# A change to a kernel

A Trainium2 kernel in raw Bass for eight cores. Each change is traced through the code before it is run; then its result is given, and at the end why.

## The inputs

From the reference program:

~~~python
D_MODEL = 1024
BATCH = 8
SEQ = 2048
DEPTH = 2
DEC_BATCH = 128
DEC_SEQ = 1
PAST_LEN = 16384
PAGE_SIZE = 128
N_MIXERS = 2
N_LAYERS_A = (DEPTH + 1) // 2
N_LAYERS_B = DEPTH // 2
D_FF = 2816
CONV_A_WIDTH = 31
CONV_B_WIDTH = 3
RMS_EPS = 1e-6
LN_EPS = 1e-5
FFN_RES_WEIGHT = 0.5
kernel_name = "hybrid_conformer_shortconv_decoder_step"
def setup_inputs(seed: int = 0) -> dict:
    key = jax.random.key(seed)
    ks = iter(jax.random.split(key, 32))
    f32 = jnp.float32
    D = D_MODEL
    def nrm(shape, scale):
        return jax.random.normal(next(ks), shape, f32) * scale
    def gain(shape):
        return 1.0 + 0.02 * jax.random.normal(next(ks), shape, f32)
    return {
        "x_prompt": nrm((BATCH, SEQ, D), 1.0),
        "x_sample": nrm((DEC_BATCH, DEC_SEQ, D), 1.0),
        "state_conv_a": nrm((N_LAYERS_A, DEC_BATCH, CONV_A_WIDTH - 1, D), 1.0),
        "state_conv_b": nrm((N_LAYERS_B, DEC_BATCH, CONV_B_WIDTH - 1, D), 1.0),
        "ffn1_norm": gain((DEPTH, D)),
        "ffn1_w_gate": nrm((DEPTH, D, D_FF), D ** -0.5),
        "ffn1_w_up": nrm((DEPTH, D, D_FF), D ** -0.5),
        "ffn1_w_down": nrm((DEPTH, D_FF, D), D_FF ** -0.5),
        "mix_norm": gain((DEPTH, D)),
        "ffn2_norm": gain((DEPTH, D)),
        "ffn2_w_gate": nrm((DEPTH, D, D_FF), D ** -0.5),
        "ffn2_w_up": nrm((DEPTH, D, D_FF), D ** -0.5),
        "ffn2_w_down": nrm((DEPTH, D_FF, D), D_FF ** -0.5),
        "final_norm": gain((D,)),
        "a_w_pw1": nrm((N_LAYERS_A, D, 2 * D), D ** -0.5),
        "a_b_pw1": nrm((N_LAYERS_A, 2 * D), 0.02),
        "a_w_dw": nrm((N_LAYERS_A, CONV_A_WIDTH, D), CONV_A_WIDTH ** -0.5),
        "a_b_dw": nrm((N_LAYERS_A, D), 0.02),
        "a_ln_g": gain((N_LAYERS_A, D)),
        "a_ln_b": nrm((N_LAYERS_A, D), 0.02),
        "a_w_pw2": nrm((N_LAYERS_A, D, D), D ** -0.5),
        "a_b_pw2": nrm((N_LAYERS_A, D), 0.02),
        "b_w_in": nrm((N_LAYERS_B, D, 3 * D), D ** -0.5),
        "b_w_conv": nrm((N_LAYERS_B, CONV_B_WIDTH, D), CONV_B_WIDTH ** -0.5),
        "b_w_out": nrm((N_LAYERS_B, D, D), D ** -0.5),
    }
~~~

## The kernel

This version passes the check below. Parts that the changes do not touch are left out, as marked.

~~~python
import collections
import contextlib
import numpy as np
import concourse.bass as bass
import concourse.mybir as mybir
from concourse.bass_utils import run_bass_kernel_spmd
F32 = mybir.dt.float32
BF16 = mybir.dt.bfloat16
U8 = mybir.dt.uint8
I16 = mybir.dt.int16
U32 = mybir.dt.uint32
AF = mybir.ActivationFunctionType
# ... lines 13 to 19 left out
TT = SEQ + NSAMP
KC = 8
CA_W = 31
CB_W = 3
TILES = [(0, 412), (412, 412), (824, 412), (1236, 412), (1648, 416)]
NT = len(TILES)
# ... lines 26 to 32 left out
C_MIXN = (16, 24)
# ... lines 34 to 57 left out
HB_W = 2080
O_X = 0
O_XN = O_X + KC * TT * 4
O_HB = O_XN + KC * TT * 2
# ... lines 62 to 65 left out
O_ONES = O_MASK + 64
O_ST = O_ONES + 256
O_RS = O_ST + 4096
O_SQ = O_RS + 4096
O_S = O_SQ + 8192
O_CB = O_S
# ... lines 72 to 83 left out
O_ACCB = max(O_SB + 4096, O_QS + 512)
ARENA = O_ACCB + 1024
class Prog:
# ... lines 87 to 91 left out
    def tick(self, sem, amount):
        self.cnt[sem] = self.cnt.get(sem, 0) + amount
        return (sem, self.cnt[sem])
    def wait(self, eng, tk):
        if tk is None:
            return
        sem, val = tk
        if self.waited[eng].get(sem, 0) >= val:
            return
        self.waited[eng][sem] = val
        self.ops[eng].append(("wait", sem, val))
    def emit(self, eng, fn, waits=(), sem="auto", amount=1):
        for w in waits:
            self.wait(eng, w)
        if sem == "auto":
            sem = "p_" + eng
        tk = None
        if sem is not None:
            tk = self.tick(sem, amount)
        self.ops[eng].append(("op", fn, (sem, amount) if sem is not None else None))
        return tk
def build_program(stop_after=6):
    nc = bass.Bass("TRN2", target_bir_lowering=False)
    P = Prog()
# ... lines 116 to 141 left out
    arena = es.enter_context(nc.sbuf_tensor("arena", [128, ARENA], U8))
    psum = es.enter_context(nc.psum_tensor("ps", [128, 8, 512], F32))
    def view(off, shape, dt):
        isz = 4 if dt in (F32, U32) else 2
        n = int(np.prod(shape))
        v = arena[:, off:off + n * isz].bitcast(dt)
        if len(shape) == 1:
            return v
        if len(shape) == 2:
            return v.rearrange("p (a b) -> p a b", a=shape[0])
        if len(shape) == 3:
            return v.rearrange("p (a b c) -> p a b c", a=shape[0], b=shape[1])
        raise ValueError
    X = view(O_X, [KC, TT], F32)
    XN = view(O_XN, [KC, TT], BF16)
    HB = view(O_HB, [KC, HB_W], BF16)
    WR = view(O_WR, [NSLOT, SLOT_ELEMS], BF16)
    CONST = view(O_CONST, [NCONST], F32)
    ONES = view(O_ONES, [128], BF16)
    ST = view(O_ST, [2, 512], F32)
    RS = view(O_RS, [2, 512], F32)
    SQ = view(O_SQ, [KC, 512], BF16)
# ... lines 164 to 166 left out
    ACCB = view(O_ACCB, [512], BF16)
# ... lines 168 to 179 left out
    SA = view(O_SA, [2, NSAMP, 30], F32)
    SO = view(O_SO, [NSAMP, 30], F32)
# ... lines 182 to 197 left out
    def ccol(c0, n=1):
        return CONST[:, c0:c0 + n]
    class Banks:
# ... lines 201 to 205 left out
        def get(self, n):
            out = []
            for _ in range(n):
                out.append(self.rr)
                self.rr = (self.rr + 1) % self.nrot
            return out
        def stat(self):
            b = 6 + self.srr
            self.srr ^= 1
            return b
        def wait_free(self, b):
            for tk in self.free[b]:
                P.wait("pe", tk)
            self.free[b] = []
        def release(self, b, *tks):
            self.free[b] = [t for t in tks if t is not None]
    PS = Banks()
    def slot_view(slot, shape):
        n = int(np.prod(shape))
        return WR[:, slot, 0:n].rearrange("p (a b) -> p a b", a=shape[0])
    class WRing:
        def __init__(self):
# ... lines 228 to 231 left out
            self.load_tk = {}
            self.cursor = 0
        def plan(self, src, shape, tag):
            self.units.append((src, shape, tag))
        def topup(self):
            while self.next_dma < len(self.units) and self.free_slots:
                v = self.next_dma
# ... lines 239 to 247 stand in the diff
        def acquire(self, tag):
            u = self.cursor
            assert self.units[u][2] == tag, (self.units[u][2], tag)
            self.cursor += 1
            self.topup()
            assert u in self.load_tk, "weight ring exhausted (too many units held)"
            return u, slot_view(self.slot_of[u], self.units[u][1]), self.load_tk[u]
        def release(self, u, tk):
# ... lines 256 to 263 stand in the diff
        return wmat[r0 * 128:(r0 + nrows_chunks) * 128, c0:c0 + width].rearrange("(r p) f -> p r f", p=128)
    def plan_ffn(name, wg, wu, wd):
        for (j0, n) in FFN_GROUPS:
            for jp in range(0, n, 2):
                W.plan(colblock(wg, (j0 + jp) * 128), [KC, 256], name + "g%d" % (j0 + jp))
                W.plan(colblock(wu, (j0 + jp) * 128), [KC, 256], name + "u%d" % (j0 + jp))
            for mp in range(4):
                W.plan(rowblock(wd, j0, n, mp * 256), [n, 256], name + "d%d_%d" % (j0, mp))
    phases = ["ffn1_0", "mixA", "ffn2_0", "ffn1_1", "mixB", "ffn2_1", "final"]
    if stop_after >= 0:
        plan_ffn("f10", w_f1g[0], w_f1u[0], w_f1d[0])
    if stop_after >= 1:
        for cp in range(4):
            W.plan(colblock(w_pw1, cp * 256), [KC, 256], "pw1a%d" % cp)
            W.plan(colblock(w_pw1, 1024 + cp * 256), [KC, 256], "pw1g%d" % cp)
        for mp in range(4):
            W.plan(colblock(w_pw2, mp * 256), [KC, 256], "pw2_%d" % mp)
    if stop_after >= 2:
        plan_ffn("f20", w_f2g[0], w_f2u[0], w_f2d[0])
    if stop_after >= 3:
        plan_ffn("f11", w_f1g[1], w_f1u[1], w_f1d[1])
    if stop_after >= 4:
        for cp in range(4):
            W.plan(colblock(w_bin, 1024 + cp * 256), [KC, 256], "binc%d" % cp)
            W.plan(colblock(w_bin, 2048 + cp * 256), [KC, 256], "binh%d" % cp)
            W.plan(colblock(w_bin, cp * 256), [KC, 256], "binb%d" % cp)
        for mp in range(4):
            W.plan(colblock(w_bout, mp * 256), [KC, 256], "bout%d" % mp)
    if stop_after >= 5:
# ... lines 293 to 299 stand in the diff
    rs_free = [None]
    sq_guard = [None]
    acc_free = [None]
    accb_free = {}
    out_tks = []
    def st_next():
        s = st_rr[0]
        st_rr[0] ^= 1
        return s
# ... lines 309 to 318 stand in the diff
    P.wait("dve", c_tk)
    P.wait("pool", c_tk)
    P.wait("pe", ones_tk)
    class Norm:
        def __init__(self, gcol, final=False):
            self.gcol = gcol
# ... lines 325 to 332 stand in the diff
            self.tail_sq = None
        def sq_chunk(self, ti, m, tk):
            t0, w = TILES[ti]
            split = self.final and ti == NT - 1
            if split and m >= KC - 2:
                a = P.emit("act", (lambda e, m=m, t0=t0, w=w: e.activation(
                    out=HB[:, m, 0:w], in_=X[:, m, t0:t0 + w], func=AF.Square)), waits=[tk])
                self.tail_sq = a
                return
            nr = self.ring.shape[1] - 1
            buf = self.ring[:, 0 if m == 0 else 1 + (m - 1) % nr, :]
            last = m == (KC - 3 if split else KC - 1)
            guard = acc_free[0] if m == 0 else (self.add_tk.get((ti, m - nr)) if m > nr else acc_free[0])
            a = P.emit("act", (lambda e, m=m, t0=t0, w=w, buf=buf: e.activation(
                out=buf[:, 0:w], in_=X[:, m, t0:t0 + w], func=AF.Square)), waits=[tk, guard, sq_free[0], sq_guard[0]])
            self.sq[ti, m] = a
            if m == 0:
                return
            acc = self.ring[:, 0, :]
            accb = self.accb.get(ti, ACCB)
            bfree = accb_free.get(ti in self.accb) if last else None
            self.add_tk[ti, m] = P.emit("pool", (lambda e, w=w, buf=buf, acc=acc, accb=accb, last=last: e.tensor_tensor(
                out=accb[:, 0:w] if last else acc[:, 0:w], in0=acc[:, 0:w], in1=buf[:, 0:w], op=ALU.add)),
                waits=[self.sq[ti, 0], a, self.add_tk.get((ti, m - 1)), bfree])
# ... lines 357 to 392 stand in the diff
            bank, p1 = self.stat.pop(ti)
            a2 = P.emit("act", (lambda e, w=w, bank=bank: e.activation(out=RS[:, 0, 0:w], in_=psum[:, bank, 0:w], func=AF.Ln,
                                                                         scale=1.0 / D, bias=ccol(C_EPS_RMS))),
                        waits=[p1, rs_free[0]])
            P.wait("act", a2)
            self.rs_bank = bank
            self.rs_tk = P.emit("act", (lambda e, w=w, bank=bank: e.activation(
                out=psum[:, bank, 0:w], in_=RS[:, 0, 0:w], func=AF.Exp, scale=-0.5)), waits=[x_tk[ti]])
            rs_free[0] = self.rs_tk
        def apply(self, ti, c):
            t0, w = TILES[ti]
            dst = X if self.final else XN
            d = P.emit("dve", (lambda e, c=c, t0=t0, w=w, dst=dst, gcol=self.gcol, bank=self.rs_bank: e.scalar_tensor_tensor(
                out=dst[:, c, t0:t0 + w], in0=X[:, c, t0:t0 + w], scalar=ccol(gcol + c), in1=psum[:, bank, 0:w],
                op0=ALU.mult, op1=ALU.mult)), waits=[self.rs_tk])
            if self.final and c % 2 == 1:
                out_tks.append(P.emit("sp", (lambda e, c=c, t0=t0, w=w: e.dma_start(
                    out=ydst[:, c - 1:c + 1, t0:t0 + w], in_=X[:, c - 1:c + 1, t0:t0 + w])),
                    waits=[d], sem="out", amount=16))
            if c == KC - 1:
# ... lines 413 to 427 stand in the diff
                nrm.rstd(ti)
            else:
                nrm.apply(ti, c)
                n -= 1
    def need(ti):
        while any(t == ti for (_, t, _) in later):
            pump(1)
    SUM_AT = 3
    NORMAL_ORDER = [(jj, ti) for jj in range(2) for ti in range(NT)]
    FIRST_ORDER = [(0, 0), (0, 1), (1, 0), (1, 1), (0, 2), (1, 2), (0, 3), (1, 3), (0, 4), (1, 4)]
    def tiled_final_stage(emit_item, nxt):
        for ti in range(NT):
            for m in range(KC):
                emit_item(ti, m)
                if nxt is not None:
                    pump(2 if nxt.final else 1)
                    if m == SUM_AT and ti > 0:
# ... lines 445 to 490 stand in the diff
                mm = m % 2
                (b,) = PS.get(1)
                PS.wait_free(b)
                P.wait("pe", h_tk[ti])
                P.wait("pe", lt)
                pk = None
                for jj in range(n):
                    pk = P.emit("pe", (lambda e, jj=jj, mm=mm, t0=t0, w=w, b=b, wdv=wdv, n=n: e.matmul(
                        psum[:, b, 0:w], wdv[:, jj, mm * 128:(mm + 1) * 128], HB[:, jj, t0:t0 + w],
# ... lines 500 to 506 stand in the diff
                last_pe = pk
                if sq is not None:
                    sq.sq_chunk(ti, m, dd)
            if gi < len(FFN_GROUPS) - 1:
                for mp in range(4):
                    ud, wdv, ltd = W.acquire(name + "d%d_%d" % (j0, mp))
                    for mm in range(2):
                        for ti in range(5):
                            down_item(mp * 2 + mm, ti, wdv, ltd)
                    W.release(ud, last_pe)
            else:
                us = [W.acquire(name + "d%d_%d" % (j0, mp)) for mp in range(4)]
                tiled_final_stage(lambda ti, m: down_item(m, ti, us[m // 2][1], us[m // 2][2], nxt), nxt)
# ... lines 520 to 522 left out
    def mixer_a(prev_pe, nxt):
# ... lines 524 to 533 left out
        def relay_store(c, tk):
            vst_free[c % 4] = P.emit("sp", (lambda e, c=c: e.dma_start(
                out=vb[c * 128:(c + 1) * 128, :], in_=VST[:, c % 4, :])), waits=[tk, zp], sem="vs%d" % c, amount=16)
            vb_tk[c] = vst_free[c % 4]
        def relay_load(c):
            vbc = vb[c * 128:(c + 1) * 128, :].rearrange("(g r) (q t) -> q r g t", g=4, q=PH)
            for q in range(PH):
                rl_tk[c] = P.emit("sp", (lambda e, c=c, q=q: e.dma_start(
                    out=V4[32 * q:32 * q + 32, c * 4:c * 4 + 4, VPAD:VW], in_=vbc[q])),
                    waits=[vb_tk[c]], sem="rl%d" % c, amount=16)
# ... lines 544 to 556 left out
        last_pe = None
# ... lines 558 to 561 left out
        def sa_load(c):
            sl = c % 2
            sa_ld[sl] = P.emit("sp", (lambda e, sl=sl, c=c: e.dma_start(
                out=SA[:, sl].rearrange("p s k -> p (s k)"), in_=sA[c * 128:(c + 1) * 128, :])),
                waits=[sa_free[sl]], sem="ld_sa%d" % sl, amount=16)
        def sample_conv(c, vs_tk):
            sl = c % 2
            d0 = P.emit("dve", (lambda e, sl=sl, c=c: e.tensor_tensor(
                out=SO[:, :, :], in0=SA[:, sl], in1=WDW[:, c, 0:30].unsqueeze(1).broadcast_to([128, NSAMP, 30]),
                op=ALU.mult)), waits=[sa_ld[sl], so_free[0]])
# ... lines 572 to 574 left out
            d2 = P.emit("dve", (lambda e, c=c: e.scalar_tensor_tensor(
                out=TB_s, in0=VS[:, c, :], scalar=WDW[:, c, 30:31], in1=TA_s, op0=ALU.mult, op1=ALU.add)), waits=[vs_tk])
            P.wait("dve", d2)
            cs_tk[0] = P.emit("dve", (lambda e, c=c: e.tensor_scalar(
                out=CSB[:, c, :], in0=TB_s, scalar1=ccol(C_BDW + c), scalar2=None, op0=ALU.add)), waits=[])
            a1 = P.emit("act", (lambda e, sl=sl: e.activation(out=SO[:, :, 0:29], in_=SA[:, sl, :, 1:30], func=AF.Copy)),
# ... lines 581 to 583 left out
            o = P.emit("sp", (lambda e, c=c: e.dma_start(out=nas[c * 128:(c + 1) * 128, :],
                                                         in_=SO.rearrange("p s k -> p (s k)"))),
                       waits=[a2], sem="so", amount=16)
            so_free[0] = o
            out_tks.append(o)
# ... lines 589 to 593 left out
            build_taps(i_)
        for cp in range(4):
            ua, wav, lta = W.acquire("pw1a%d" % cp)
            ug, wgv, ltg = W.acquire("pw1g%d" % cp)
            for it_i, (cc, ti) in enumerate(FIRST_ORDER if cp == 0 else NORMAL_ORDER):
                if True:
                    c = cp * 2 + cc
# ... lines 601 to 610 stand in the diff
                    P.wait("pe", ltg)
                    PS.wait_free(bg)
                    for k in range(KC):
                        pk = P.emit("pe", (lambda e, k=k, cc=cc, t0=t0, w=w, bg=bg, wgv=wgv: e.matmul(
                            psum[:, bg, 0:w], wgv[:, k, cc * 128:(cc + 1) * 128], XN[:, k, t0:t0 + w],
                            start=(k == 0), stop=(k == KC - 1))), sem="auto" if k == KC - 1 else None)
                    s = st_next()
                    a = P.emit("act", (lambda e, s=s, w=w, bg=bg, c=c: e.activation(
                        out=ST[:, s, 0:w], in_=psum[:, bg, 0:w], func=AF.Sigmoid, bias=ccol(C_BPW1 + 8 + c), scale=1.0)),
                        waits=[pk, st_free[s]])
                    PS.release(bg, a)
                    wp = w if ti < NT - 1 else LASTP
                    dd = P.emit("dve", (lambda e, s=s, ba=ba, c=c, t0=t0, wp=wp: e.scalar_tensor_tensor(
                        out=VST[:, c % 4, t0:t0 + wp], in0=psum[:, ba, 0:wp], scalar=ccol(C_BPW1 + c), in1=ST[:, s, 0:wp],
                        op0=ALU.add, op1=ALU.mult)), waits=[a, pk, vst_free[c % 4]])
                    if ti > 0:
                        o = ti * PW - 8 - t0
                        v_tk = P.emit("dve", (lambda e, s=s, ba=ba, c=c, o=o, q=ti - 1: e.scalar_tensor_tensor(
                            out=VLAST[:, c, :, q], in0=psum[:, ba, o:o + 8], scalar=ccol(C_BPW1 + c), in1=ST[:, s, o:o + 8],
                            op0=ALU.add, op1=ALU.mult)))
                    if ti == NT - 1:
                        relay_store(c, dd)
                        dd = P.emit("dve", (lambda e, s=s, ba=ba, c=c, wp=wp: e.scalar_tensor_tensor(
                            out=VS[:, c, :], in0=psum[:, ba, wp:wp + NSAMP], scalar=ccol(C_BPW1 + c), in1=ST[:, s, wp:wp + NSAMP],
                            op0=ALU.add, op1=ALU.mult)))
                    elif ti > 0:
                        dd = v_tk
# ... lines 638 to 644 stand in the diff
            W.release(ua, last_pe)
            W.release(ug, last_pe)
        out_tks.append(P.emit("sp", lambda e: e.dma_start(out=nap.rearrange("(c p) k -> p c k", p=128),
                                                         in_=VLAST.rearrange("p c t q -> p c (t q)")[:, :, 2:32]),
                              waits=[v_tk], sem="out", amount=16))
        NITEM = len(items)
        cx_tk = [None] * 5
# ... lines 652 to 665 left out
        def evict(i, b, pk):
# ... lines 667 to 672 left out
            a = P.emit("act", (lambda e, c=c, b=b, i=i: e.activation(
                out=cslot(i), in_=psum[:, b, :], func=AF.Identity, bias=ccol(C_BDW + c), scale=1.0)), waits=w8)
# ... lines 675 to 682 left out
        def stat_mm(i, tk):
# ... lines 684 to 691 left out
            for bk, mv in ((s1b, CBB), (s2b, CQ)):
                for g in range(4):
                    t = P.emit("pe", (lambda e, c=c, r=r, bk=bk, mv=mv, g=g: e.matmul(
                        psum[32 * g:32 * g + 32, bk, :], ONES[:, 0:32], mv[:, r, :],
                        start=(c == 0), stop=(c == KC - 1), tile_position=(0, 32 * g))),
                        sem="auto" if (bk == s2b and g == 3) else None)
            q_free[r] = t
            return t
        def chain_square(w, st_last, banks):
            return P.emit("act", (lambda e, w=w, s1b=banks[0]: e.activation(
                out=MV[:, 0, 0:w], in_=psum[:, s1b, 0:w], func=AF.Square, scale=1.0 / D)), waits=[st_last, mv_free[0]])
        def chain_var(w, a2, banks):
            mv_free[0] = P.emit("dve", (lambda e, w=w, s2b=banks[1]: e.scalar_tensor_tensor(
                out=MV[:, 1, 0:w], in0=psum[:, s2b, 0:w], scalar=1.0 / D, in1=MV[:, 0, 0:w],
                op0=ALU.mult, op1=ALU.subtract)), waits=[a2])
# ... lines 707 to 740 left out
        def sample_mm(tk):
# ... lines 742 to 744 left out
            for bk, mv in zip(banks, (CBB_S, CQ_S)):
                PS.wait_free(bk)
                for c in range(KC):
                    t = P.emit("pe", (lambda e, c=c, bk=bk, mv=mv: e.matmul(
                        psum[:, bk, 0:NSAMP], ONES, mv[:, c, :], start=(c == 0), stop=(c == KC - 1))),
                        sem="auto" if c == KC - 1 else None)
            return banks, t
        def sample_apply(d3, banks):
# ... lines 753 to 755 left out
            z = P.emit("dve", (lambda e, s1b=banks[0]: e.scalar_tensor_tensor(
                out=CSB, in0=psum[:, s1b:s1b + 1, 0:NSAMP].broadcast_to(bc), scalar=-1.0 / D, in1=CSB,
                op0=ALU.mult, op1=ALU.add)), waits=[d3])
# ... lines 759 to 763 left out
            cx_tk[4] = P.emit("act", lambda e: e.activation(out=XN[:, :, SEQ:SEQ + NSAMP], in_=CSB, func=AF.Silu), waits=[z])
        us = [W.acquire("pw2_%d" % mp) for mp in range(4)]
        def pw2_item(ti, m):
            nonlocal last_pe
            t0, w = TILES[ti]
            _, w2v, lt = us[m // 2]
            mm = m % 2
            (b,) = PS.get(1)
            PS.wait_free(b)
            for need in PW2_NEEDS[ti]:
                P.wait("pe", cx_tk[need])
            P.wait("pe", lt)
            pk = None
            for k in range(KC):
                pk = P.emit("pe", (lambda e, k=k, mm=mm, t0=t0, w=w, b=b, w2v=w2v: e.matmul(
                    psum[:, b, 0:w], w2v[:, k, mm * 128:(mm + 1) * 128], XN[:, k, t0:t0 + w],
                    start=(k == 0), stop=(k == KC - 1))), sem="auto" if k == KC - 1 else None)
            last_pe = pk
# ... lines 782 to 788 stand in the diff
                return dd
            return update
        stat_tk = {}
        chain_of = {}
        PS.nrot = 4
        PS.rr = 0
        for sl_ in range(2):
            P.wait("act", st_free[sl_])
        P.wait("act", sq_free[0])
        P.wait("dve", sq_free[0])
# ... lines 799 to 819 left out
        for i, (ti, c) in enumerate(items):
# ... lines 821 to 824 left out
            pk = None
            sl = i % DG_SLOTS
            n = JTAPS[ti]
            for j in range(n):
                for g in range(4):
                    last = (j == n - 1 and g == 3)
                    pk = P.emit("pe", (lambda e, j=j, g=g, c=c, b=b, sl=sl, n=n: e.matmul(
# ... lines 832 to 834 left out
                        sem="auto" if last else None)
            last_pe = pk
# ... lines 837 to 863 left out
        def tail_step(m):
# ... lines 865 to 868 left out
            elif m == 1:
# ... lines 870 to 872 left out
            elif m == 2:
                ln_dve(PH - 1, 2)
            else:
                for c_ in {3: (3,), 4: (4,), 5: (5, 6), 6: (7, 8)}.get(m, ()):
                    ln_dve(PH - 1, c_)
                    ln_act(PH - 1, c_)
        update0()
        sums = {}
# ... lines 881 to 887 stand in the diff
            for m in range(KC):
                pw2_item(ti, m)()
                if nxt is not None:
                    if ti == 1:
                        todo = [(0, c) for c in range(KC)] if m == 0 else []
                    elif ti == 3:
                        todo = [(2 + m // 4, 2 * (m % 4) + j) for j in range(2)]
                    else:
                        todo = [(1 if ti == 2 else ti, m)]
                    for (tt, c) in todo:
                        nxt.sq_chunk(tt, c, x_w[(c, tt)])
# ... lines 899 to 905 left out
        st_free[0] = silu_tk[20]
        st_free[1] = silu_tk[21]
        sq_guard[0] = mv_free[0]
        for (u2, _, _) in us:
# ... lines 910 to 913 left out
    def mixer_b(prev_pe, nxt):
        WCB = CONST[:, C_WCB:C_WCB + KC * CB_W].rearrange("p (c k) -> p c k", c=KC)
        sb_tk = P.emit("sp", lambda e: e.dma_start(out=SBI, in_=sB.rearrange("(c p) s -> p c s", p=128)),
                       waits=[prev_pe], sem="ld_sb", amount=16)
        SBI4 = SBI.rearrange("p c (s k) -> p c s k", k=2)
        SBO4 = SBO.rearrange("p c (s k) -> p c s k", k=2)
        last_pe = None
# ... lines 921 to 927 left out
        TR4 = TR.rearrange("p (q t) -> p q t", q=PH)
        def acquire(kind, cp):
            units[kind, cp] = W.acquire("bin%s%d" % (kind, cp))
        def gemm(kind, c, ti):
            nonlocal last_pe
            t0, w = TILES[ti]
            _, wv, lt = units[kind, c // 2]
# ... lines 935 to 945 stand in the diff
            last_pe = pk
            return bk, pk
        def u_item(c, ti):
            ub = c % 2
            t0, w = TILES[ti]
            wp = w if ti < NT - 1 else LASTP
            bc, pkc = gemm("c", c, ti)
            bh, pkh = gemm("h", c, ti)
            s = st_next()
            a = P.emit("act", (lambda e, s=s, w=w, bc=bc: e.activation(out=ST[:, s, 0:w], in_=psum[:, bc, 0:w], func=AF.Copy)),
                       waits=[pkc, st_free[s]])
            PS.release(bc, a)
            du = P.emit("dve", (lambda e, s=s, ub=ub, bh=bh, t0=t0, wp=wp: e.tensor_tensor(
                out=UR[:, ub, t0:t0 + wp], in0=ST[:, s, 0:wp], in1=psum[:, bh, 0:wp], op=ALU.mult)),
                waits=[a, pkh, u_free[ub]])
            dus = du
            if ti == NT - 1:
                dus = P.emit("dve", (lambda e, s=s, c=c, bh=bh, wp=wp: e.tensor_tensor(
                    out=US[:, c, :], in0=ST[:, s, wp:wp + NSAMP], in1=psum[:, bh, wp:wp + NSAMP], op=ALU.mult)),
# ... lines 965 to 971 stand in the diff
            ub = c % 2
            ubl_tk = P.emit("act", (lambda e, ub=ub, c=c: e.activation(
                out=UBL[:, c, :], in_=UR[:, ub, PW * 3 - 1:SEQ:PW], func=AF.Copy)), waits=[du, sb_tk])
            P.emit("act", (lambda e, c=c: e.activation(out=SBO4[:, c, :, 0], in_=SBI4[:, c, :, 1], func=AF.Copy)),
                   waits=[sb_tk])
            sbo_tk = P.emit("act", (lambda e, c=c: e.activation(out=SBO4[:, c, :, 1], in_=US[:, c, :], func=AF.Copy)),
                            waits=[dus])
        def conv_stage(c, du, dus):
# ... lines 980 to 999 left out
            t2 = P.emit("dve", (lambda e, c=c: e.scalar_tensor_tensor(
                out=TBS, in0=SBI4[:, c, :, 1], scalar=WCB[:, c, 1:2], in1=TAS, op0=ALU.mult, op1=ALU.add)), waits=[a_s])
# ... lines 1002 to 1004 left out
        def y_stage(c):
            for ti, (t0, w) in enumerate(TILES):
                wp = w if ti < NT - 1 else LASTP
                bb, pk = gemm("b", c, ti)
                P.wait("dve", t_tk[c])
                yy = P.emit("dve", (lambda e, c=c, t0=t0, wp=wp, bb=bb: e.tensor_tensor(
                    out=HB[:, c, t0:t0 + wp], in0=TR[:, t0:t0 + wp], in1=psum[:, bb, 0:wp], op=ALU.mult)), waits=[pk])
# ... lines 1012 to 1018 left out
        for cp in range(KC // 2):
            for kind in "chb":
                acquire(kind, cp)
            c0 = 2 * cp
            if cp == 0:
                order = [(0, 0), (0, 1), (0, 2), (1, 0), (1, 1), (0, 3), (1, 2), (0, 4), (1, 3), (1, 4)]
            else:
                order = [(c0 + j, ti) for j in range(2) for ti in range(NT)]
# ... lines 1027 to 1041 left out
        out_tks.append(P.emit("sp", lambda e: e.dma_start(out=nbp.rearrange("(c p) k -> p c k", p=128), in_=UBL),
                              waits=[ubl_tk], sem="out", amount=16))
        out_tks.append(P.emit("sp", lambda e: e.dma_start(out=nbs.rearrange("(c p) s -> p c s", p=128), in_=SBO),
                              waits=[sbo_tk], sem="out", amount=16))
        us = [W.acquire("bout%d" % mp) for mp in range(4)]
        def bout_item(ti, m):
            nonlocal last_pe
            t0, w = TILES[ti]
            _, wov, lt = us[m // 2]
            mm = m % 2
            (b,) = PS.get(1)
            PS.wait_free(b)
            P.wait("pe", xn_tk_b[ti])
            P.wait("pe", lt)
            pk = None
            for k in range(KC):
                pk = P.emit("pe", (lambda e, k=k, mm=mm, t0=t0, w=w, b=b, wov=wov: e.matmul(
                    psum[:, b, 0:w], wov[:, k, mm * 128:(mm + 1) * 128], HB[:, k, t0:t0 + w],
# ... lines 1060 to 1066 stand in the diff
            last_pe = pk
            if nxt is not None:
                nxt.sq_chunk(ti, m, dd)
        tiled_final_stage(bout_item, nxt)
        for (uo, _, _) in us:
            W.release(uo, last_pe)
        return last_pe
    xn_tk_b = [None] * 5
    ydst = yT.rearrange("(c p) t -> p c t", p=128)
    norms = [Norm(C_FFN1N[0]), Norm(C_MIXN[0]), Norm(C_FFN2N[0]), Norm(C_FFN1N[1]), Norm(C_MIXN[1]), Norm(C_FFN2N[1]),
             Norm(C_FINN, final=True)]
# ... lines 1078 to 1097 stand in the diff
        last = mixer_b(last, nx(4))
    if stop_after >= 5:
        last = ffn("f21", nx(5))
    while later:
        pump(KC)
    if stop_after < 6:
        for ti, (t0, w) in enumerate(TILES):
            out_tks.append(P.emit("sp", (lambda e, t0=t0, w=w: e.dma_start(out=ydst[:, :, t0:t0 + w], in_=X[:, :, t0:t0 + w])),
                                  waits=[x_tk[ti]], sem="out", amount=16))
    for sem in ("out", "so"):
        if sem in P.cnt:
            P.wait("sp", (sem, P.cnt[sem]))
    assert W.cursor == len(W.units) and W.next_dma == len(W.units)
# ... lines 1111 to 1134 left out
    with nc.Block() as block:
        @block.tensor
        def _(e):
            replay("pe", e)
        @block.scalar
        def _(e):
            replay("act", e)
        @block.vector
        def _(e):
            replay("dve", e)
        @block.gpsimd
        def _(e):
            replay("pool", e)
        @block.sync
        def _(e):
# ... lines 1150 to 1242 left out
~~~

## The check

Each version is built for the chip and then run in the instruction-level simulator with its race detector on. The run must end, and the outputs must be finite and agree with the reference within bounds. A version can fail by a data race, a semaphore race, a deadlock, NaN or inf, wrong values, a read of memory that it has not written, or a refusal by the build. The simulator fills memory that was never written with NaN and refuses most reads of bytes that still belong to an earlier tile. The race detector takes semaphore waits and drains, with what follows from them, as order. Queue order serves between TensorE's matmuls and transposes, except in the row-tile case below; on another engine it does not order a compute instruction's write after an earlier compute instruction's read, whatever the distance. It also counts as data races, when nothing orders them, two engines on one PSUM bank and 32-partition quadrant, reads included; two matmuls from different row tiles of one tiling mode into one bank and quadrant; and two Pool instructions in which different Q7 cores both read or both write the same 16 partitions, the cores being counted from each operand's start partition. A wait on an engine's compute instruction covers its earlier compute instructions. Most reads of SBUF or PSUM bytes last written under another tensor's name are refused, padding included.

## Change 1, to the kernel above

~~~diff
--- before.py
+++ after.py
@@ -239,9 +239,13 @@
                 slot, ftk = self.free_slots.pop(0)
                 src, shape, _ = self.units[v]
                 dst = slot_view(slot, shape)
-                prio = ld_x[0] if v == 0 else (ld_x[4] if v == 2 else None)
+                gate = []
+                if v == 0:
+                    gate = [ld_x[0, 1]]
+                elif v in (2, 4):
+                    gate = [self.load_tk[v - 2], self.load_tk[v - 1]]
                 tk = P.emit("pool", (lambda e, dst=dst, src=src: e.dma_start(out=dst, in_=src)),
-                            waits=[ftk, prio], sem="w%d" % slot, amount=16)
+                            waits=[ftk] + gate, sem="w%d" % slot, amount=16)
                 self.load_tk[v] = tk
                 self.slot_of[v] = slot
                 self.next_dma += 1
@@ -256,8 +260,8 @@
             self.free_slots.append((self.slot_of[u], tk))
             self.topup()
     W = WRing()
-    ld_x = []
-    x_ld = []
+    ld_x = {}
+    X_PIECES = [4, 4, 1, 1, 1]
     def colblock(wmat, c0, width=256):
         return wmat[:, c0:c0 + width].rearrange("(k p) f -> p k f", p=128)
     def rowblock(wmat, r0, nrows_chunks, c0, width=256):
@@ -293,7 +297,7 @@
         plan_ffn("f21", w_f2g[1], w_f2u[1], w_f2d[1])
     x_tk = [None] * 5
     x_w = {}
-    xn_tk = [None] * 5
+    xn_tk = [[None] * KC for _ in range(NT)]
     st_free = [None, None]
     st_rr = [0]
     sq_free = [None]
@@ -309,10 +313,14 @@
     c_tk = P.emit("sp", lambda e: e.dma_start(out=CONST, in_=consts), sem="ld_c", amount=16)
     xsrc = xT.rearrange("(c p) t -> p c t", p=128)
     for ti, (t0, w) in enumerate(TILES):
-        x_tk[ti] = P.emit("sp", (lambda e, t0=t0, w=w: e.dma_start(out=X[:, :, t0:t0 + w], in_=xsrc[:, :, t0:t0 + w])),
-                          sem="ld_x%d" % ti, amount=16)
-        ld_x.append(x_tk[ti])
-        x_ld.append(x_tk[ti])
+        np_ = KC // X_PIECES[ti]
+        for j in range(X_PIECES[ti]):
+            ld_x[ti, j] = P.emit("sp", (lambda e, t0=t0, w=w, c0=j * np_, c1=(j + 1) * np_: e.dma_start(
+                out=X[:, c0:c1, t0:t0 + w], in_=xsrc[:, c0:c1, t0:t0 + w])),
+                waits=[x_tk[ti - 1] if 0 < ti < NT - 1 else None], sem="ld_x%d_%d" % (ti, j), amount=16)
+            x_tk[ti] = ld_x[ti, j]
+    def x_ld(ti, c):
+        return ld_x[ti, c * X_PIECES[ti] // KC]
     wq_tk = P.emit("sp", lambda e: e.dma_start(out=WQF, in_=wq), sem="ld_wq", amount=16)
     ones_tk = P.emit("dve", lambda e: e.memset(ONES, 1.0))
     P.wait("act", c_tk)
@@ -325,8 +333,6 @@
             self.final = final
             self.stat = {}
             self.sq = {}
-            self.sqbuf = {}
-            self.override = {}
             self.ring = SQF
             self.accb = {}
             self.add_tk = {}
@@ -357,36 +363,40 @@
             if last:
                 acc_free[0] = self.add_tk[ti, m]
                 self.sq[ti] = self.add_tk[ti, m]
-        def part1a(self, ti):
+        def pieces_in(self, ti):
             t0, w = TILES[ti]
-            ob = self.override.get(ti, SQ)
-            a1 = P.emit("act", (lambda e, t0=t0, w=w, ob=ob: e.activation(out=ob[:, :, 0:w], in_=X[:, :, t0:t0 + w], func=AF.Square)),
-                        waits=[x_tk[ti], None if ti in self.override else sq_free[0]])
-            self.sqbuf[ti] = ob
-            self.sq[ti] = a1
+            n = KC // X_PIECES[ti]
+            bank = PS.stat()
+            PS.wait_free(bank)
+            p1 = None
+            for j in range(X_PIECES[ti]):
+                c0 = j * n
+                a = P.emit("act", (lambda e, t0=t0, w=w, c0=c0, n=n: e.activation(
+                    out=SQ[:, c0:c0 + n, 0:w], in_=X[:, c0:c0 + n, t0:t0 + w], func=AF.Square)),
+                    waits=[ld_x[ti, j], sq_free[0]])
+                P.wait("pe", a)
+                for c in range(c0, c0 + n):
+                    p1 = P.emit("pe", (lambda e, c=c, w=w, bank=bank: e.matmul(
+                        psum[:, bank, 0:w], ONES, SQ[:, c, 0:w], start=(c == 0), stop=(c == KC - 1))),
+                        sem="auto" if c == KC - 1 else None)
+            sq_free[0] = p1
+            self.stat[ti] = (bank, p1)
         def part1b(self, ti):
             t0, w = TILES[ti]
             a1 = self.sq.pop(ti)
             bank = PS.stat()
             PS.wait_free(bank)
             P.wait("pe", a1)
-            sqb = self.sqbuf.pop(ti, None)
-            if sqb is not None:
-                cols = [sqb[:, c, 0:w] for c in range(KC)]
-            else:
-                cols = [self.accb.get(ti, ACCB)[:, 0:w]]
-                if self.tail_sq is not None and ti == NT - 1:
-                    P.wait("pe", self.tail_sq)
-                    cols += [HB[:, m, 0:w] for m in (KC - 2, KC - 1)]
+            cols = [self.accb.get(ti, ACCB)[:, 0:w]]
+            if self.tail_sq is not None and ti == NT - 1:
+                P.wait("pe", self.tail_sq)
+                cols += [HB[:, m, 0:w] for m in (KC - 2, KC - 1)]
             p1 = None
             for j, col in enumerate(cols):
                 p1 = P.emit("pe", (lambda e, j=j, w=w, bank=bank, col=col, n=len(cols): e.matmul(
                     psum[:, bank, 0:w], ONES, col, start=(j == 0), stop=(j == n - 1))),
                     sem="auto" if j == len(cols) - 1 else None)
-            if sqb is not None:
-                sq_free[0] = p1
-            else:
-                accb_free[ti in self.accb] = p1
+            accb_free[ti in self.accb] = p1
             self.stat[ti] = (bank, p1)
         def rstd(self, ti):
             t0, w = TILES[ti]
@@ -413,15 +423,17 @@
                 PS.release(self.rs_bank, d)
                 if self.final:
                     x_tk[ti] = d
-                else:
-                    xn_tk[ti] = d
+            if not self.final:
+                xn_tk[ti][c] = d
     later = collections.deque()
     def queue_norm(nrm, ti):
         later.append((nrm, ti, -1))
         for c in range(KC):
             later.append((nrm, ti, c))
-    def pump(n):
+    def pump(n, hold=False):
         while later and n > 0:
+            if hold and later[0][2] < 0:
+                return
             nrm, ti, c = later.popleft()
             if c < 0:
                 nrm.part1b(ti)
@@ -445,46 +457,91 @@
                         queue_norm(nxt, ti - 1)
         if nxt is not None:
             queue_norm(nxt, NT - 1)
-    def ffn(name, nxt):
+    def start_group(acquire, release, products, gate):
+        nrm = norms[0]
+        nrm.ring = view(O_CB, [8, 512], F32)
+        nrm.pieces_in(0)
+        nrm.rstd(0)
+        for c in range(KC):
+            nrm.apply(0, c)
+        for jp in (0, 2, 4):
+            acquire(jp)
+        waiting = [products(hj, 0) for hj in (0, 1)]
+        nrm.pieces_in(1)
+        nrm.rstd(1)
+        for c in range(KC):
+            nrm.apply(1, c)
+        for it in waiting:
+            gate(*it)
+        order = [(0, 1), (1, 1), (2, 0), (3, 0), (2, 1), (3, 1), (4, 0), (5, 0), (4, 1), (5, 1)]
+        order += [(hj, 2) for hj in range(6)]
+        order += [(2 * jp + j, ti) for jp in range(3) for ti in (3, 4) for j in range(2)]
+        squares = {2: (2, 0), 3: (2, 4), 7: (3, 0), 8: (3, 4), 11: (4, 0), 12: (4, 4)}
+        sums = {7: 2, 12: 3, 15: 4}
+        for i, (hj, ti) in enumerate(order):
+            gate(*products(hj, ti))
+            if i in squares:
+                tt, c0 = squares[i]
+                for c in range(c0, c0 + 4):
+                    nrm.sq_chunk(tt, c, x_ld(tt, c))
+            pump(4)
+            if i in sums:
+                queue_norm(nrm, sums[i])
+            if (hj, ti) in ((1, 4), (3, 4), (5, 4)):
+                release(hj - 1)
+    def ffn(name, nxt, start=False, hold=3):
         last_pe = None
         for gi, (j0, n) in enumerate(FFN_GROUPS):
             h_tk = [None] * 5
-            for jp in range(0, n, 2):
-                ug, wgv, ltg = W.acquire(name + "g%d" % (j0 + jp))
-                uu, wuv, ltu = W.acquire(name + "u%d" % (j0 + jp))
-                first = (gi == 0 and jp == 0)
-                for it_i, (jj, ti) in enumerate(FIRST_ORDER if first else NORMAL_ORDER):
-                    if True:
-                        hj = jp + jj
-                        t0, w = TILES[ti]
-                        need(ti)
-                        bg, bu = PS.get(2)
-                        P.wait("pe", xn_tk[ti])
-                        P.wait("pe", ltg)
-                        PS.wait_free(bg)
-                        for k in range(KC):
-                            P.emit("pe", (lambda e, k=k, jj=jj, t0=t0, w=w, bg=bg, wgv=wgv: e.matmul(
-                                psum[:, bg, 0:w], wgv[:, k, jj * 128:(jj + 1) * 128], XN[:, k, t0:t0 + w],
-                                start=(k == 0), stop=(k == KC - 1))), sem=None)
-                        P.wait("pe", ltu)
-                        PS.wait_free(bu)
-                        for k in range(KC):
-                            pk = P.emit("pe", (lambda e, k=k, jj=jj, t0=t0, w=w, bu=bu, wuv=wuv: e.matmul(
-                                psum[:, bu, 0:w], wuv[:, k, jj * 128:(jj + 1) * 128], XN[:, k, t0:t0 + w],
-                                start=(k == 0), stop=(k == KC - 1))), sem="auto" if k == KC - 1 else None)
-                        s = st_next()
-                        a = P.emit("act", (lambda e, s=s, w=w, bg=bg: e.activation(out=ST[:, s, 0:w], in_=psum[:, bg, 0:w], func=AF.Silu)),
-                                   waits=[pk, st_free[s]])
-                        dd = P.emit("dve", (lambda e, s=s, w=w, bu=bu, hj=hj, t0=t0: e.tensor_tensor(
-                            out=HB[:, hj, t0:t0 + w], in0=ST[:, s, 0:w], in1=psum[:, bu, 0:w], op=ALU.mult)), waits=[a])
-                        PS.release(bg, a)
-                        PS.release(bu, dd)
-                        st_free[s] = dd
-                        h_tk[ti] = dd if h_tk[ti] is None or dd[1] > h_tk[ti][1] else h_tk[ti]
-                        last_pe = pk
-                        pump(KC if len(later) > 2 * KC else 2)
-                W.release(ug, last_pe)
-                W.release(uu, last_pe)
+            pairs = {}
+            def acquire(jp):
+                pairs[jp] = W.acquire(name + "g%d" % (j0 + jp)), W.acquire(name + "u%d" % (j0 + jp))
+            def release(jp):
+                for (u, _, _) in pairs[jp]:
+                    W.release(u, last_pe)
+            def products(hj, ti):
+                nonlocal last_pe
+                (_, wgv, ltg), (_, wuv, ltu) = pairs[hj - hj % 2]
+                jj = hj % 2
+                t0, w = TILES[ti]
+                need(ti)
+                bg, bu = PS.get(2)
+                P.wait("pe", ltg)
+                PS.wait_free(bg)
+                for k in range(KC):
+                    P.wait("pe", xn_tk[ti][k])
+                    P.emit("pe", (lambda e, k=k, jj=jj, t0=t0, w=w, bg=bg, wgv=wgv: e.matmul(
+                        psum[:, bg, 0:w], wgv[:, k, jj * 128:(jj + 1) * 128], XN[:, k, t0:t0 + w],
+                        start=(k == 0), stop=(k == KC - 1))), sem=None)
+                P.wait("pe", ltu)
+                PS.wait_free(bu)
+                for k in range(KC):
+                    pk = P.emit("pe", (lambda e, k=k, jj=jj, t0=t0, w=w, bu=bu, wuv=wuv: e.matmul(
+                        psum[:, bu, 0:w], wuv[:, k, jj * 128:(jj + 1) * 128], XN[:, k, t0:t0 + w],
+                        start=(k == 0), stop=(k == KC - 1))), sem="auto" if k == KC - 1 else None)
+                last_pe = pk
+                return hj, ti, bg, bu, pk
+            def gate(hj, ti, bg, bu, pk):
+                t0, w = TILES[ti]
+                s = st_next()
+                a = P.emit("act", (lambda e, s=s, w=w, bg=bg: e.activation(out=ST[:, s, 0:w], in_=psum[:, bg, 0:w], func=AF.Silu)),
+                           waits=[pk, st_free[s]])
+                dd = P.emit("dve", (lambda e, s=s, w=w, bu=bu, hj=hj, t0=t0: e.tensor_tensor(
+                    out=HB[:, hj, t0:t0 + w], in0=ST[:, s, 0:w], in1=psum[:, bu, 0:w], op=ALU.mult)), waits=[a])
+                PS.release(bg, a)
+                PS.release(bu, dd)
+                st_free[s] = dd
+                h_tk[ti] = dd
+            if start and gi == 0:
+                start_group(acquire, release, products, gate)
+            else:
+                for jp in range(0, n, 2):
+                    acquire(jp)
+                    first = (gi == 0 and jp == 0)
+                    for it_i, (jj, ti) in enumerate(FIRST_ORDER if first else NORMAL_ORDER):
+                        gate(*products(jp + jj, ti))
+                        pump(2 if it_i < hold else 3, hold=it_i < hold)
+                    release(jp)
             def down_item(m, ti, wdv, lt, sq=None):
                 nonlocal last_pe
                 t0, w = TILES[ti]
@@ -500,7 +557,7 @@
                         start=(jj == 0), stop=(jj == n - 1))), sem="auto" if jj == n - 1 else None)
                 dd = P.emit("dve", (lambda e, m=m, t0=t0, w=w, b=b: e.scalar_tensor_tensor(
                     out=X[:, m, t0:t0 + w], in0=psum[:, b, 0:w], scalar=0.5, in1=X[:, m, t0:t0 + w],
-                    op0=ALU.mult, op1=ALU.add)), waits=[x_w.get((m, ti), x_ld[ti]), pk])
+                    op0=ALU.mult, op1=ALU.add)), waits=[x_w.get((m, ti), x_ld(ti, m)), pk])
                 PS.release(b, dd)
                 x_w[(m, ti)] = dd
                 x_tk[ti] = dd
@@ -601,10 +658,10 @@
                     t0, w = TILES[ti]
                     need(ti)
                     ba, bg = PS.get(2)
-                    P.wait("pe", xn_tk[ti])
                     P.wait("pe", lta)
                     PS.wait_free(ba)
                     for k in range(KC):
+                        P.wait("pe", xn_tk[ti][k])
                         P.emit("pe", (lambda e, k=k, cc=cc, t0=t0, w=w, ba=ba, wav=wav: e.matmul(
                             psum[:, ba, 0:w], wav[:, k, cc * 128:(cc + 1) * 128], XN[:, k, t0:t0 + w],
                             start=(k == 0), stop=(k == KC - 1))), sem=None)
@@ -638,7 +695,7 @@
                     PS.release(ba, dd)
                     st_free[s] = dd
                     last_pe = pk
-                    pump(2)
+                    pump(3, hold=cp == 0 and it_i < 3)
                     if ti == NT - 1:
                         sample_conv(c, dd)
                         relay_load(c)
@@ -782,7 +839,7 @@
             def update():
                 dd = P.emit("dve", (lambda e, m=m, t0=t0, w=w, b=b: e.scalar_tensor_tensor(
                     out=X[:, m, t0:t0 + w], in0=psum[:, b, 0:w], scalar=ccol(C_BPW2 + m), in1=X[:, m, t0:t0 + w],
-                    op0=ALU.add, op1=ALU.add)), waits=[x_w.get((m, ti), x_ld[ti]), pk])
+                    op0=ALU.add, op1=ALU.add)), waits=[x_w.get((m, ti), x_ld(ti, m)), pk])
                 PS.release(b, dd)
                 x_w[(m, ti)] = dd
                 x_tk[ti] = dd
@@ -881,7 +938,7 @@
         if nxt is not None:
             nxt.ring = SQA
             nxt.accb = {0: ACCB0, 2: ACCB0, 4: ACCB0}
-            sums = {(2, 2): 0, (3, 1): 1, (4, 0): 2, (4, 4): 3}
+            sums = {(2, 2): 0, (3, 1): 1, (4, 0): 2, (4, 6): 3}
         for ti in range(1, NT):
             if ti == 3:
                 PS.nrot = 6
@@ -935,11 +992,11 @@
             cc = c % 2
             need(ti)
             (bk,) = PS.get(1)
-            P.wait("pe", xn_tk[ti])
             P.wait("pe", lt)
             PS.wait_free(bk)
             pk = None
             for k in range(KC):
+                P.wait("pe", xn_tk[ti][k])
                 pk = P.emit("pe", (lambda e, k=k, cc=cc, t0=t0, w=w, bk=bk, wv=wv: e.matmul(
                     psum[:, bk, 0:w], wv[:, k, cc * 128:(cc + 1) * 128], XN[:, k, t0:t0 + w],
                     start=(k == 0), stop=(k == KC - 1))), sem="auto" if (k == KC - 1) else None)
@@ -965,7 +1022,7 @@
                     waits=[sb_tk])
             PS.release(bh, dus)
             st_free[s] = dus
-            pump(2)
+            pump(3, hold=c == 0 and ti < 2)
             return du, dus
         def u_states(c, du, dus):
             nonlocal ubl_tk, sbo_tk
@@ -1060,7 +1117,7 @@
                     start=(k == 0), stop=(k == KC - 1))), sem="auto" if k == KC - 1 else None)
             dd = P.emit("dve", (lambda e, m=m, t0=t0, w=w, b=b: e.tensor_tensor(
                 out=X[:, m, t0:t0 + w], in0=psum[:, b, 0:w], in1=X[:, m, t0:t0 + w], op=ALU.add)),
-                waits=[x_w.get((m, ti), x_ld[ti]), pk])
+                waits=[x_w.get((m, ti), x_ld(ti, m)), pk])
             PS.release(b, dd)
             x_w[(m, ti)] = dd
             x_tk[ti] = dd
@@ -1078,20 +1135,12 @@
     def nx(i):
         return norms[i + 1] if i + 1 <= stop_after else None
     last = None
-    for ti_ in (0, 1):
-        norms[0].part1a(ti_)
-        queue_norm(norms[0], ti_)
-        pump(KC)
-    norms[0].override = {3: view(O_CB, [KC, 512], BF16), 4: view(O_CB + 8192, [KC, 512], BF16)}
-    for ti_ in (2, 3, 4):
-        norms[0].part1a(ti_)
-        queue_norm(norms[0], ti_)
     if stop_after >= 0:
-        last = ffn("f10", nx(0))
+        last = ffn("f10", nx(0), start=True)
     if stop_after >= 1:
         last = mixer_a(last, nx(1))
     if stop_after >= 2:
-        last = ffn("f20", nx(2))
+        last = ffn("f20", nx(2), hold=6)
     if stop_after >= 3:
         last = ffn("f11", nx(3))
     if stop_after >= 4:
~~~

### Trace

1. Hunks in order.
- topup: unit 0 waits for X piece (0,1); units 2 and 4 wait for the two loads before them.
- ld_x becomes a dict; X_PIECES = [4,4,1,1,1]; xn_tk becomes a 5 x 8 table.
- X loads: 4+4+1+1+1 = 11 DMAs, one semaphore each, some chained; x_ld becomes a function.
- Norm: override, sqbuf and part1a go; pieces_in is added (SQ, banks 6/7); part1b reads only ACCB or ACCB0, plus the final tail.
- apply stores a token per chunk; pump gains hold.
- start_group is new: fp32 ring at O_CB, own orders for products, squares and sums.
- ffn is split into acquire, release, products and gate; down_item uses x_ld(ti, m).
- mixer_a: per-chunk waits, pump(3, hold), sum of tile 3 moved from (4,4) to (4,6). mixer_b: per-chunk waits and pump(3).
- Driver: the opening loops go; start=True for f10, hold=6 for f20.

2. X loads. Tile 0, j=0..3: np_=2, chunks 0-1, 2-3, 4-5, 6-7. At ti=1, x_tk[0] is ld_x[0,3]. In the ti=1 loop the wait expression reads x_tk[0] each time, so no piece waits on itself. Tile 4 has no wait. x_ld(1,7) = ld_x[1, 28//8=3], and x_ld(2,7) = ld_x[2,0]. Every piece has its own semaphore, so no two DMAs in flight share a count. Sound.

3. Weight gate. Unit 2 reads load_tk[0] and load_tk[1], set in earlier trips of the same while loop. Unit 0 waits for ld_x[0,1], emitted before any acquire. These are Pool waits on DMAs already issued or independent, so no cycle arises. Are three pairs available at once? acquire(0), (2), (4) hold six units; NSLOT is in a left-out line. The passing code holds at least four d-units at once; whether six fit is guarded by an assert, and no printed line contradicts it.

4. pieces_in(0): PS.stat() gives bank 6. Squares write SQ[:, 0:2] after ld_x[0,0]; PE waits for each a, and its matmuls over c=0..7 carry start at 0 and stop at 7. sq_free[0] = p1. For tile 1, bank 7, the squares wait for sq_free[0], so SQ is not overwritten under the tile 0 matmuls. rstd waits for p1, which covers all pieces; apply on DVE waits for rs_tk. X chunk reads by apply are therefore ordered after all four DMAs. rstd(1) writes RS after rs_free. Fine.

5. Product banks. products(0,0) takes banks 0,1 and products(1,0) takes 2,3, both before any gate. pieces_in(1) uses bank 7. The gates then run and release 0..3 before get(2) returns 4,5 and then 0,1. release precedes the next wait_free on those banks in emission. Is anything waiting on an unemitted token? No.

6. Ring. view(O_CB, [8,512], F32) is 8*512*4 = 16384 bytes, equal to the two removed overrides of 8192 each, so the footprint is unchanged. nr = 8-1 = 7; for m=1..7 buf is 1+(m-1)%7 = 1..7, with no reuse inside a tile. Across tiles, the guard is acc_free[0], the last add of the previous tile. Add m=1 waits for squares 0 and 1, and adds m=2..7 each wait for add m-1 and their own square. The fp32 ring is protected.

7. ACCB. norms[0].accb is {} and start_group leaves it so; tiles 2, 3 and 4 all use ACCB. The last add (m=7) writes `accb[:, 0:w]` with `bfree = accb_free.get(ti in self.accb)`, the key being False. That entry is set only by part1b, `accb_free[ti in self.accb] = p1`. So the write is safe only if part1b of the previous tile was emitted before. Is that so?

8. Run the loop. The order by index: 2 (2,0), 3 (3,0), 4 (2,1), 5 (3,1), 6 (4,0), 7 (5,0), 8 (4,1), 9 (5,1), 10 (0,2).
- i=2: sq_chunk tile 2, c=0..3. i=3: c=4..7; add(2,7) writes ACCB, with bfree None (first use).
- i=7: sq_chunk tile 3, c=0..3; pump(4) finds later empty; then queue_norm(nrm, 2).
- i=8: products(4,1) calls need(1), and tile 1 is not in later, so nothing is pumped. gate follows. Then sq_chunk tile 3, c=4..7, emits add(3,7) into ACCB. accb_free.get(False) is still None. Only after that does pump(4) run part1b(2), whose matmul reads ACCB.

9. Does something else order the two? add(3,7) on Pool waits for squares (3,0) and (3,7) and add(3,6). Square (3,7) waits for the X load, acc_free[0] = add(2,7), and sq_free[0] = p1 of tile 1; through the ACT queue it follows the gate of i=8, hence at most PE's products of i=8. The part1b(2) matmul is a later PE instruction, with its token not yet made, so no wait of add(3,7) can cover it. In the other direction, PE waits for self.sq.pop(2) = add(2,7) and for bank 6 free (DVE apply of tile 0). Neither leads to add(3,7). A Pool write and a PE read of the same ACCB bytes are left unordered. Weight DMAs on Pool before this wait on loads only; the first release comes at (1,4), index 17 or later.

10. Intent could still be met if the sum were taken elsewhere; part1b has only the ACCB column, since tail_sq is None here. The same pattern repeats: i=12 emits squares (4,4..7), with add(4,7) into ACCB, and queues tile 3 only afterwards. Its bfree is p1 of tile 2, which does not cover part1b(3).

11. If add(3,7) lands first, tile 2 also gets tile 3's sums, so wrong values are possible too. The Trainium skill says of the overview that unsynced concurrent access to one memory by independent engines is a real hazard.

12. Other places. mixer_a: accb {0,2,4: ACCB0}. Tile 3's ACCB sum queued at (4,6) is not overwritten by tile 4, whose last add goes to ACCB0 after part1b(2) was queued at (4,0). Moving (4,4) to (4,6) holds there. tiled_final_stage queues ti-1 at m=3 and pumps at m=4, before m=7: correct order. Per-chunk waits in GEMMs: each k waits for its own apply token on DVE, and need(ti) has emitted them all. With hold, pump returns at a leading -1 entry, while need calls pump(1) without hold, so no endless loop.

13. Weighing: the ACCB write-after-read between Pool and PE is certain in the program text, whatever the timing; it arises in the first FFN, before any output. Wrong values would be only a possible consequence. The forecast is a data race on ACCB between add(3,7) and the tile 2 sum matmul.

Verdict before the run: it fails with a data race (chance of passing: 4 in 100).

### Result

The version failed with a data race.

~~~text
RaceCondition: Single-core race (core 0)
WRITE(arena) without proper synchronization with prior op READ(arena) which is PE instruction #193, but this WRITE is only synchronized with PE instructions through #192.
Prior Instruction I-244 :  PE Matmult wait:S[p_pool]>=7 out=[dt.float32@ps_set+3072:[[4096, 128], [1, 412]]] in=[dt.bfloat16@arena_set+105696:[[106208, 128], [1, 412]], dt.bfloat16@arena_set+81504:[[106208, 128], [1, 128]]] start_tensor_calc=True stop_tensor_calc=True tile_size=(128, 128) tile_position=(0, 0)  update:S[p_pe]++1
Current Instruction I-18160 :  PL TensorTensor out=[dt.bfloat16@arena_set+105696:[[106208, 128], [1, 412]]] in=[dt.float32@arena_set+44912:[[53104, 128], [1, 412]], dt.float32@arena_set+48496:[[53104, 128], [1, 412]]] op=AluOpType.add  update:S[p_pool]++1
~~~

## Trying a fix

Steps 8 and 9 found it: PE #193 is part1b(2) into bank 6 (3072 / 512), and the Pool add is add(3,7), ordered only through #192, products(4,1). Each sum must be pumped before the next last add; index 12 repeats the slip, so both keys of `sums` move.

~~~diff
--- before.py
+++ after.py
@@ -478,5 +478,5 @@
         order += [(2 * jp + j, ti) for jp in range(3) for ti in (3, 4) for j in range(2)]
         squares = {2: (2, 0), 3: (2, 4), 7: (3, 0), 8: (3, 4), 11: (4, 0), 12: (4, 4)}
-        sums = {7: 2, 12: 3, 15: 4}
+        sums = {6: 2, 10: 3, 15: 4}
         for i, (hj, ti) in enumerate(order):
             gate(*products(hj, ti))
~~~

Tile 2 is queued at index 6 and summed by the pump of index 7, so add(3,7) at index 8 finds that sum's token in accb_free. Tile 3 is queued at 10 and summed at 11, before add(4,7) at 12. Both sums wait only for adds already emitted, and two pumps of four empty tile 2's queue, so no cycle appears. The remaining risk is a second race, in the mixers or a left-out line, that this one hid. Chance of passing: 82 in 100.

The patched version passed the check.

The run confirms that with keys 6 and 10 no race on `ACCB` remains; the patched version was not run on a chip. The patch cures the fault and gives up only a later place for two sums. Moving `pump(4)` before the squares, with key 12 made 11, would also put each sum before the next last add (not run). The forecast's "Both sums wait only for adds already emitted" leaves out `PS.wait_free(bank)`, which asks for the last applies of tiles 0 and 1, also already emitted; PE had waited for both in `products`, so no wait is added.

## Why change 1 failed

The rule that decides the case comes from the message: one engine's write needs a wait that covers another engine's earlier read of the same bytes. Here that wait can come from `bfree`, which is looked up when the add is emitted, or from the ACT squares, which follow a gate's wait for PE products (the message's "through #192"). Either covers only PE instructions already emitted, so the sum that reads `ACCB` has to be emitted first.

A chip would be exposed too (not run): the Trainium skill's architecture page calls unsynchronised access by two engines a real hazard.

In the earlier kernel `norms[0]` squared into `SQ` and the overrides, never `ACCB`.

The trace in hindsight. Steps 7 to 9 decided it, and they hold. Step 10's second pair, add(4,7) against `part1b(3)`, follows from the same code but is not in the message; the patched version closes it by moving key 12 to 10, though no run showed that pair alone. The six-unit question of step 3 rested on left-out lines for `NSLOT`; the build settles it, as its assert would fire. Step 12's mixer check rested partly on left-out lines around the sums; the pass of the patched version answers it for the checker only.

To carry over. When sums are rescheduled around a shared accumulator whose guard is a token looked up at emission, list for each tile whether the reader is emitted before the next tile's last write. A token not yet made gives no wait, or a stale one.
